# A change to a kernel

A Trainium2 kernel in Tile. Each change is traced through the code before it is run; then its result is given, and at the end why.

## The reference

~~~python
import math
import jax, jax.numpy as jnp
from jax import lax
import numpy as np
D_MODEL = 1024
BATCH = 1
SEQ = 2048
DEPTH = 1
HEAD_DIM = 64
CONV_WIDTH = D_MODEL // 2
CONV_GROUPS = CONV_WIDTH // HEAD_DIM
CONV_K = 3
LRU_WIDTH = D_MODEL
LRU_HEADS = LRU_WIDTH // HEAD_DIM
LRU_CONV_K = 4
LRU_C = 8.0
MIX_WIDTH = CONV_WIDTH + LRU_WIDTH
IN_COLS = 3 * CONV_WIDTH + 2 * LRU_WIDTH
D_FF = 4 * D_MODEL
EPS = 1e-6
kernel_name = "hymba_style_shortconv_rglru_block"
def rmsnorm(x, g):
    xf = x.astype(jnp.float32)
    y = xf * lax.rsqrt(jnp.mean(xf * xf, axis=-1, keepdims=True) + EPS)
    return (y * g.astype(jnp.float32)).astype(x.dtype)
def causal_dwconv(x, w):
    k_len = w.shape[0]
    s = x.shape[1]
    xp = jnp.pad(x, ((0, 0), (k_len - 1, 0), (0, 0)))
    y = w[0] * xp[:, 0:s]
    for k in range(1, k_len):
        y = y + w[k] * xp[:, k:k + s]
    return y
def block_diag_linear(x, w, b):
    bt, s, _ = x.shape
    xh = x.reshape(bt, s, LRU_HEADS, HEAD_DIM)
    y = jnp.einsum('bshi,hij->bshj', xh, w).reshape(bt, s, LRU_WIDTH)
    return y + b
def rg_lru(x, w_a, b_a, w_x, b_x, lam):
    r = jax.nn.sigmoid(block_diag_linear(x, w_a, b_a).astype(jnp.float32))
    i = jax.nn.sigmoid(block_diag_linear(x, w_x, b_x).astype(jnp.float32))
    log_a = -LRU_C * r * jax.nn.softplus(-lam.astype(jnp.float32))
    a = jnp.exp(log_a)
    mult = jnp.sqrt(-jnp.expm1(2.0 * log_a))
    bx = mult * (i * x.astype(jnp.float32))
    def combine(lhs, rhs):
        a1, b1 = lhs
        a2, b2 = rhs
        return a1 * a2, a2 * b1 + b2
    _, h = lax.associative_scan(combine, (a, bx), axis=1)
    return h.astype(x.dtype)
def setup_inputs(seed: int = 0) -> dict:
    key = jax.random.key(seed)
    ks = jax.random.split(key, 20)
    L = DEPTH
    nrm = jax.random.normal
    x = nrm(ks[0], (BATCH, SEQ, D_MODEL), jnp.float32)
    norm_mix_g = 1.0 + 0.02 * nrm(ks[1], (L, D_MODEL), jnp.float32)
    w_in = nrm(ks[2], (L, D_MODEL, IN_COLS), jnp.float32) * D_MODEL ** -0.5
    conv_w = nrm(ks[3], (L, CONV_K, CONV_WIDTH), jnp.float32) * CONV_K ** -0.5
    rnn_conv_w = nrm(ks[4], (L, LRU_CONV_K, LRU_WIDTH), jnp.float32) * LRU_CONV_K ** -0.5
    rnn_conv_b = 0.01 * nrm(ks[5], (L, LRU_WIDTH), jnp.float32)
    w_a = nrm(ks[6], (L, LRU_HEADS, HEAD_DIM, HEAD_DIM), jnp.float32) * HEAD_DIM ** -0.5
    b_a = 0.01 * nrm(ks[7], (L, LRU_WIDTH), jnp.float32)
    w_x = nrm(ks[8], (L, LRU_HEADS, HEAD_DIM, HEAD_DIM), jnp.float32) * HEAD_DIM ** -0.5
    b_x = 0.01 * nrm(ks[9], (L, LRU_WIDTH), jnp.float32)
    a_c = jax.random.uniform(ks[10], (L, LRU_WIDTH), jnp.float32, 0.9, 0.999)
    s = a_c ** (1.0 / LRU_C)
    lru_lambda = jnp.log(s) - jnp.log1p(-s)
    g_norm_conv = 1.0 + 0.02 * nrm(ks[11], (L, CONV_WIDTH), jnp.float32)
    g_norm_rnn = 1.0 + 0.02 * nrm(ks[12], (L, LRU_WIDTH), jnp.float32)
    w_out = nrm(ks[13], (L, MIX_WIDTH, D_MODEL), jnp.float32) * MIX_WIDTH ** -0.5
    norm_mlp_g = 1.0 + 0.02 * nrm(ks[14], (L, D_MODEL), jnp.float32)
    w_mlp_in = nrm(ks[15], (L, D_MODEL, D_FF), jnp.float32) * D_MODEL ** -0.5
    w_mlp_out = nrm(ks[16], (L, D_FF, D_MODEL), jnp.float32) * D_FF ** -0.5
    final_norm_g = 1.0 + 0.02 * nrm(ks[17], (D_MODEL,), jnp.float32)
    return {"x": x, "norm_mix_g": norm_mix_g, "w_in": w_in, "conv_w": conv_w,
            "rnn_conv_w": rnn_conv_w, "rnn_conv_b": rnn_conv_b,
            "w_a": w_a, "b_a": b_a, "w_x": w_x, "b_x": b_x,
            "lru_lambda": lru_lambda, "g_norm_conv": g_norm_conv,
            "g_norm_rnn": g_norm_rnn, "w_out": w_out, "norm_mlp_g": norm_mlp_g,
            "w_mlp_in": w_mlp_in, "w_mlp_out": w_mlp_out,
            "final_norm_g": final_norm_g}
def reference(x, norm_mix_g, w_in, conv_w, rnn_conv_w, rnn_conv_b, w_a, b_a,
              w_x, b_x, lru_lambda, g_norm_conv, g_norm_rnn, w_out,
              norm_mlp_g, w_mlp_in, w_mlp_out, final_norm_g):
    split_pts = [CONV_WIDTH, 2 * CONV_WIDTH, 3 * CONV_WIDTH,
                 3 * CONV_WIDTH + LRU_WIDTH]
    for l in range(DEPTH):
        h = rmsnorm(x, norm_mix_g[l])
        u = jnp.einsum('bsd,dc->bsc', h, w_in[l])
        gate_b, gate_c, v, x_r, g = jnp.split(u, split_pts, axis=-1)
        y_conv = gate_b * causal_dwconv(gate_c * v, conv_w[l])
        xr = causal_dwconv(x_r, rnn_conv_w[l]) + rnn_conv_b[l]
        y_rnn = rg_lru(xr, w_a[l], b_a[l], w_x[l], b_x[l], lru_lambda[l])
        y_rnn = y_rnn * jax.nn.gelu(g)
        y = jnp.concatenate([rmsnorm(y_conv, g_norm_conv[l]),
                             rmsnorm(y_rnn, g_norm_rnn[l])], axis=-1)
        x = x + jnp.einsum('bsc,cd->bsd', y, w_out[l])
        h = rmsnorm(x, norm_mlp_g[l])
        z = jnp.square(jax.nn.relu(jnp.einsum('bsd,df->bsf', h, w_mlp_in[l])))
        x = x + jnp.einsum('bsf,fd->bsd', z, w_mlp_out[l])
    return rmsnorm(x, final_norm_g)
_drawn_inputs = setup_inputs
def setup_inputs(seed=0):
    import zlib
    import numpy as np
    out = dict(_drawn_inputs(seed))
    spreads = {}
    factors = {'b_a': 28.086,
     'b_x': 21.869,
     'g_norm_conv': 82.129,
     'g_norm_rnn': 62.939,
     'norm_mlp_g': 13.776,
     'final_norm_g': 23.358}
    for name, (base, spread) in spreads.items():
        noise = np.random.default_rng([zlib.crc32(name.encode()), seed]).standard_normal(out[name].shape)
        drawn = base * np.exp(spread * noise) if base else spread * noise
        out[name] = __import__('jax').numpy.asarray(drawn.astype(out[name].dtype))
    for name, factor in factors.items():
        out[name] = (out[name] * factor).astype(out[name].dtype)
    return out
~~~

## The kernel

This version passes the check below. Parts that the changes do not touch are left out, as marked.

~~~python
from contextlib import ExitStack, nullcontext
import concourse.bass as bass
import concourse.tile as tile
from concourse import mybir
from concourse._compat import with_exitstack
from concourse.masks import make_identity
F32 = mybir.dt.float32
F32R = mybir.dt.float32r
AF = mybir.ActivationFunctionType
ALU = mybir.AluOpType
MUL, ADD, SUB, MAX = ALU.mult, ALU.add, ALU.subtract, ALU.max
P = 128
SEQ = 2048
D = 1024
KD = D // P
TB = 512
NB = SEQ // TB
NT = TB // P
# ... lines 19 to 21 left out
DFF = 4096
NS = DFF // 512
EPS = 1e-6
# ... lines 25 to 27 left out
AHEAD = 1
# ... lines 29 to 34 left out
ORDER = (1, 2, 6, 5, 7, 3, 4)
# ... lines 36 to 42 left out
ROWS = [
    ("norm_mix_g", 8),
    ("conv_w", 12),
    ("rnn_conv_w", 32),
    ("rnn_conv_b", 8),
    ("b_a", 8),
    ("b_x", 8),
# ... lines 50 to 55 stand in the diff
    ctx: ExitStack,
    tc: tile.TileContext,
# ... lines 58 to 64 stand in the diff
    x_t,
    params,
    gate_w,
    out,
):
    nc = tc.nc
    V = nc.vector
    x = x[0]
    w_out = w_out[0]
    w1 = w_mlp_in
    w2 = w_mlp_out[0]
    outf = out[0]
    cp = ctx.enter_context(tc.tile_pool(name="cp", bufs=1))
# ... lines 78 to 83 left out
    dp = ctx.enter_context(
        tc.tile_pool(name="dp", bufs=2, space=bass.MemoryType.DRAM)
# ... lines 86 to 91 left out
    def temp(name, shape=(P, 2, TB), dt=F32):
        return tp.tile(list(shape), dt, tag="t", name=name)
    def wtile(name, shape=(P, 2, TB), dt=F32):
        return wp.tile(list(shape), dt, tag="w", name=name)
    def psum(name, shape=(P, 2, TB)):
        return psp.tile(list(shape), F32, tag="ps", name=name)
    def wide(name, extra=0):
        return xp.tile([P, 2, 2 * TB + extra], F32, tag="x", name=name)
    def duo(name, shape):
        t = xp.tile([P, 2] + list(shape[1:]), F32, tag="x", name=name)
        return [t[:, 0], t[:, 1]]
# ... lines 103 to 105 left out
    def small(name):
        return sp.tile([P, NT], F32, tag=name, name=name)
    def pair(name):
        return sp.tile([P, 2 * NT], F32, tag=name, name=name)
    def load(dst, src):
        queued[0] = nc.sync.dma_start(dst, src).ins
    def spill(nm, t, queue=None):
        d = dp.tile(list(t.shape), F32, name="d_" + nm)
        (queue or nc.sync).dma_start(d, t)
        return d
# ... lines 116 to 119 left out
    def refill(nm, d, new=None):
        t = (new or temp)(nm, tuple(d.shape))
        nc.sync.dma_start(t, d)
        return t
# ... lines 124 to 129 left out
    units = []
    for n in SEQUENCE:
        f0, c0, f1, c1 = GROUPS[n]
        units.append((f0, halves(w_in, c0), WSHAPE, n))
        units.append((f1, halves(w_in, c1), WSHAPE, n))
# ... lines 135 to 141 stand in the diff
    kept = {}
    rawkept = {}
    cursor = [0]
    def round_off(hi, src, lo):
        nc.scalar.copy(hi, src)
        latest[0] = V.tensor_tensor(lo, src, hi.bitcast(F32), SUB).ins
# ... lines 148 to 156 left out
    def load_unit(u):
        if u < len(units) and u not in raws and u not in splits:
            nm, srcs, shape, _ = units[u]
            tiles = []
            for s in srcs:
                r = wtile("raw", shape)
                load(r, s)
                tiles.append(r)
            raws[u] = tiles
    def split_unit(u):
        if u >= len(units) or u in splits:
            return
        load_unit(u)
        rs = raws.pop(u)
        note_split(u, rs, [split_new(r, wtile, "w") for r in rs])
# ... lines 172 to 183 left out
    def take(nm, ahead=AHEAD):
# ... lines 185 to 210 left out
        ps = psum("ps_" + nm[0])
        for ks in (range(4), range(4, KD)):
# ... lines 213 to 219 left out
        pl = passes(y, w)
        for i, (ys, ws) in enumerate(pl):
# ... lines 222 to 229 left out
    ident = cp.tile([P, P], F32, name="ident")
# ... lines 231 to 234 left out
    xt = {}
    xtt = {}
    def x_rows(b, th, dh):
        r0 = b * TB + th * 256
# ... lines 239 to 242 left out
        for th in ths:
# ... lines 244 to 250 left out
    def x_half(b, t, dh):
        return xt[b, t // 2, dh][:, t % 2, :]
    def gain(src):
        g = temp("gain", (P, D))
        load(g, src[None, :].broadcast_to([P, D]))
        return g
    off = {}
    o = 0
    for nm, n in ROWS:
        off[nm] = o
        o += n
    prm = cp.tile([P, o], F32, name="prm")
    def par(nm, i):
        return prm[:, off[nm] + i : off[nm] + i + 1]
# ... lines 265 to 271 left out
    for k0, k1 in PIECES:
        sl = slice(k0 % 2, k0 % 2 + k1 - k0)
        load(xtt[0, k0 // 2][:, sl], x_t[0, k0 // 2][:, sl])
        sl = slice(k0 % 4, k0 % 4 + k1 - k0)
# ... lines 276 to 280 left out
    def rstd_of(dst, v, n):
        new = small if n <= NT else pair
        a, s, q = (new("rs_%s%d" % (c, n > NT))[:, :n] for c in "asq")
        V.tensor_scalar(a, v, 1.0 / D, EPS, MUL, ADD)
        root = nc.scalar.activation(s, a, AF.Sqrt)
# ... lines 286 to 291 left out
        V.tensor_scalar(q, q, -0.5, 1.5, MUL, ADD)
        V.tensor_mul(dst, s, q)
        return root.ins
    def root_of(dst, a):
        s = small("rs_s")[:, 0:1]
        q = small("rs_q")[:, 0:1]
        nc.scalar.activation(s, a, AF.Sqrt)
        V.reciprocal(s, s)
        V.scalar_tensor_tensor(q, s, a, s, MUL, MUL)
# ... lines 301 to 319 stand in the diff
        V.tensor_add(s2[0], s2[0], s2[1])
        return rstd_of(rs, s2[0], n)
    def diagonal(rs, n):
        diag = temp("diag", (P, 2, n, P), F32R)
        hi = sp.tile([P, n], F32R, tag="rs_hi", name="rs_hi")
        lo = sp.tile([P, n], F32, tag="rs_lo", name="rs_lo")
        V.tensor_copy(hi, rs)
        V.tensor_tensor(lo, rs, hi.bitcast(F32), SUB)
        for i, part in enumerate((hi.bitcast(F32), lo)):
# ... lines 329 to 334 left out
    def spread(rs, n, diag=None, ps=None):
# ... lines 336 to 339 left out
        for i in range(2):
            part = diag[:, i].rearrange("p n q -> p (n q)")
# ... lines 342 to 346 left out
    class Rows:
        def __init__(self, b, rs):
            self.b = b
            self.rs = rs
            self.s2 = [small("s2_%d" % i) for i in range(2)]
            self.raw = {}
        def fetch(self, ns=range(4)):
            for n in ns:
                self.raw[n] = temp("xq")
                load(self.raw[n], x_rows(self.b, n // 2, n % 2))
        def part(self, n):
            th, dh = n // 2, n % 2
            if n not in self.raw:
                self.fetch((n,))
            r = self.raw.pop(n)
            for k in range(2):
                c = 2 * th + k
                nc.scalar.activation(
                    r[:, k], r[:, k], AF.Square, accum_out=self.s2[dh][:, c : c + 1]
                )
        def factors(self):
            return norm_rows(self.s2, NT, self.rs)
# ... lines 369 to 387 left out
        for _ in range(WARM):
# ... lines 389 to 408 left out
        cursor[0] = 2
# ... lines 410 to 427 left out
        nc.scalar.activation(l_u, l_abs, AF.Exp, scale=-1.0)
# ... lines 429 to 447 left out
    class Lru:
        def __init__(self, c, new=temp):
            self.c = c
            self.j = c % 2
            self.new = new
# ... lines 453 to 490 left out
        def scan(self, behind=None, after=None):
# ... lines 492 to 503 left out
            V.scalar_tensor_tensor(v, v, 2.0, v, ADD, MUL)
            if behind:
                with tc.issue_after(last):
                    root = nc.scalar.activation(v, v, AF.Sqrt, scale=-1.0)
            else:
                root = nc.scalar.activation(v, v, AF.Sqrt, scale=-1.0)
            V.tensor_mul(gi, gi, v)
            V.tensor_tensor_scan(v, r, gi, state[:, c, :], MUL, ADD)
# ... lines 512 to 520 stand in the diff
        if acc is None:
            return q
        V.tensor_add(acc, acc, q)
        return acc
# ... lines 525 to 528 left out
    def load_gate(pr, raw=None):
# ... lines 530 to 547 left out
    def conv_short(pr, cv):
# ... lines 549 to 551 left out
        for j in range(2):
            c = c0 + j
            V.tensor_scalar(u[:, j, :], cv[:, j, 0 : 2 * TB], par("conv_w", c), None, MUL)
            for k in range(1, 3):
                V.scalar_tensor_tensor(
                    u[:, j, :],
                    cv[:, j, k : k + 2 * TB],
                    par("conv_w", 4 * k + c),
                    u[:, j, :],
                    MUL,
                    ADD,
# ... lines 563 to 573 stand in the diff
                q = temp("q", (P, 2 * TB))
                self.acc["A"] = add_sq(self.acc["A"], u[:, j, :], q)
                self.ys["A"].append(spill("yA", u[:, j, :], nc.gpsimd))
    class Late:
        def __init__(self, mix, u0, u1, g, gw):
            self.mix, self.u0, self.u1, self.g, self.gw = mix, u0, u1, g, gw
        def gate(self):
            self.u1.gate(self.gw)
        def scan(self, after=None):
            self.mix.out(self.u0, self.g)
            self.u1.scan(after=after)
        def out(self):
            self.mix.out(self.u1, self.g)
    def refill_u(d):
        return refill("u", d, lambda nm, shape: wide(nm))
    class Stats:
        def __init__(self, acc, n, nm):
            self.acc, self.n, self.nm = acc, n, nm
            self.ps = psum("sps", (P, 2 * NT))
        def sums(self, ts):
            for t in ts:
                nc.tensor.matmul(
                    self.ps[:, t : t + 1],
                    self.acc[:, t * P : t * P + P],
                    ones_r[:, 0:1].bitcast(F32),
                    start=True,
                    stop=True,
                )
        def rows(self):
            ss = pair("ys_" + self.nm)
            V.tensor_scalar(ss, self.ps, float(D) / self.n, None, MUL)
            r = pair("yr_" + self.nm)
            rstd_of(r, ss, 2 * NT)
            return [r[:, :NT], r[:, NT:]]
    def stats(acc, n, nm):
        st = Stats(acc, n, nm)
# ... lines 610 to 621 left out
    def fetch_y(ys, pr, blk):
        y = temp("y")
        for j in range(2):
            load(y[:, j, :], ys[2 * pr + j][:, blk * TB : blk * TB + TB])
        return y
    def weight_sums(a11, a12, a21, a22, tt=None):
        tt = V.tensor_tensor
        tt(a11, a11, a21, SUB)
        tt(a21, a21, a22, ADD)
        tt(a22, a22, a11, SUB)
        tt(a12, a12, a22, SUB)
        return {7: a11, 5: a21, 6: a22, 3: a12}
    def keep_sums(n):
        for i, t in weight_sums(*rawkept.pop(n)).items():
            kept[n, i] = spill("wk", t, nc.gpsimd)
    def split_sums(k):
# ... lines 638 to 643 stand in the diff
        nxt = [Rows(2 + k, rs_next[:, k, :]) for k in range(2)]
        us = {}
        R = temp("R")
        R2 = None
        def over(t, blk):
            return t[:, blk : blk + 1, :].broadcast_to([P, 2, TB])
        def both(nm, drain, blks=range(2), w=None):
            w = w or take(nm)
            for blk in blks:
                drain(blk, col_products(nm, w, h[blk]))
            return w
        def around(nm, drain, steps):
            w = both(nm, drain, (0,))
# ... lines 657 to 662 left out
            both(nm, drain, (1,), w)
# ... lines 664 to 667 left out
        for n in SEQUENCE:
            if n < 4:
# ... lines 670 to 733 left out
                if pr:
                    wg = both("g%d" % pr, drain_g, (0,), take("g%d" % pr, 1 + pr // 3))
                u1.conv(xin)
                last = latest[0]
                if pr == 3:
                    keep_sums(n)
                    rA = stats(mix.acc["A"], 512, "A")
# ... lines 741 to 744 left out
                if pr == 3:
                    ysA = conv_operands(fetched)
                if pr:
                    u0.gate(gw)
                    root = u0.scan((lambda: gelu(1)) if pr == 3 else None)
                late = Late(mix, u0, u1, g, gw)
                if pr < 3:
                    with tc.issue_after(last), tc.issue_after(split_kept):
                        keep_sums(n)
                continue
            if n < 6:
                pr = n - 4
                if R2 is None:
                    R2 = temp("R2")
                    nc.scalar.activation(R2, R, AF.Square)
                gc = wide("gc")
# ... lines 761 to 780 left out
            else:
                for pr in range(2):
                    u = refill_u(us[pr])
                    around(
                        "b%d" % pr, lambda blk, ps: V.tensor_mul(block(u, blk), ps, block(u, blk)), late
                    )
                    if late:
                        late.out()
# ... lines 789 to 794 stand in the diff
                    late.gate()
                ysA.append(split_y(y, "g_norm_conv", 2))
                late.scan(rounded[0])
            if t == 1:
                late.out()
        return mix, rA, ysA, between
    class In:
        def __init__(self, n):
            self.n = n
            self.ready = {}
        def fetch(self, i):
            self.ready[i] = [wtile("wr", WSHAPE, F32R) for _ in range(2)]
            for t, d in zip(self.ready[i], kept.pop((self.n, i))):
                nc.gpsimd.dma_start(t, d)
        def multiply(self, i, H):
            block_product(self, self.ready.pop(i), i, H, "in")
# ... lines 811 to 823 left out
        pl = passes(w, H[i])
# ... lines 825 to 835 left out
    class InLru(In):
        def drain(self, i):
# ... lines 838 to 860 left out
    class InConv(In):
        def drain(self, i):
# ... lines 863 to 881 left out
    class InGate(In):
        def drain(self, i):
# ... lines 884 to 904 left out
            elif i == 3:
                gated(self.u0, 1, plus(block(self.t, 1), self.w))
            elif i == 4:
                gated(self.u1, 0, self.x)
    def mixers_blocks(H, more):
        G = [InLru(n) for n in range(4)] + [InConv(n) for n in (4, 5)] + [InGate(6)]
        two = SEQUENCE[:2]
        seq = [(n, i) for n in two for i in ORDER[:2]]
# ... lines 913 to 919 stand in the diff
                p.units[1].conv(p.xin)
            elif k == 1:
                p.units[0].scan()
            elif k == 2:
                p.units[1].gate(p.gw)
                mix.out(p.units[0], p.g)
            elif k == 3:
# ... lines 927 to 930 left out
        for n in range(len(seq)):
# ... lines 932 to 940 left out
            G[s].drain(i)
# ... lines 942 to 974 left out
    class Up:
        def __init__(self, s):
            self.s = s
            self.ready = {}
            self.out = {}
        def load(self, fs=range(2)):
            for f in fs:
                pair = duo("w1", WSHAPE)
                for h in range(2):
                    load(pair[h], w1[self.s, f, h])
                if f == 0:
                    self.a11, self.a12 = pair
                else:
                    self.a21, self.a22 = pair
        def sums(self, i):
            tt = V.tensor_tensor
            if i == 6:
                self.s3 = wtile("s3", WSHAPE)
                tt(self.s3, self.a11, self.a21, SUB)
                tt(self.a21, self.a21, self.a22, ADD)
                self.s2 = self.a11
                tt(self.s2, self.a21, self.a11, SUB)
            if i == 3:
                tt(self.a12, self.a12, self.s2, SUB)
        def prepare(self, i):
            src = {1: "a11", 2: "a12", 6: "s2", 5: "a21", 7: "s3", 3: "a12", 4: "a22"}[i]
            self.ready[i] = split_new(getattr(self, src), wtile, "w")
        def multiply(self, i, H):
            block_product(self, self.ready.pop(i), i, H, "up")
        def drain(self, i, Z):
# ... lines 1005 to 1048 left out
    def w2_quarters(a):
        v = w2[512 * a : 512 * a + 512, :].rearrange("(f j p) (e n) -> f e p j n", p=P, f=2, e=2)
        return {11: v[0, 0], 21: v[1, 0], 12: v[0, 1], 22: v[1, 1]}
    W2 = {}
    W2raw = []
    def w2_load(job):
        a, p = job // 2, job % 2
        v = w2[512 * a : 512 * a + 512, :].rearrange("(f j p) n -> j p f n", p=P, f=2)[p]
        W2raw[:] = [wtile("w2", (P, D)) for _ in range(2)]
# ... lines 1058 to 1065 stand in the diff
        tt(b12, b12, b11, SUB)
        tt(b11, b11, b22, ADD)
# ... lines 1068 to 1098 stand in the diff
                elif i == 2:
                    self.y = ps
                else:
                    self.v = ps
            ps = {2: "y", 5: "v", 3: "v"}.get(i, "x")
            ps = getattr(self, ps)
            pl = passes(z, w)
            for t in ts:
                for p in range(2):
                    for n, (zs, ws) in enumerate(pl):
                        nc.tensor.matmul(
                            ps[t // 2][:, t % 2, :],
# ... lines 1111 to 1138 stand in the diff
            nc.scalar.activation(sq, x_half(b, t, i), AF.Square, accum_out=ss[:, i : i + 1])
    def finish_tile(b, t, gfin):
        rs = small("rs")[:, 0:1]
        ss = small("ss")
        finish_squares(b, t, ss, range(2))
        V.tensor_add(ss[:, 0:1], ss[:, 0:1], ss[:, 1:2])
        rstd_of(rs, ss[:, 0:1], 1)
        r0 = b * TB + t * P
        for i, sl in enumerate(HALF):
            xv = x_half(b, t, i)
            V.scalar_tensor_tensor(xv, xv, rs, gfin[:, sl], MUL, MUL)
            nc.gpsimd.dma_start(outf[r0 : r0 + P, sl], xv)
    def end_tile(b, t, gfin, ss, final):
        rs = small("rs")[:, 0:1]
# ... lines 1153 to 1155 left out
        r0 = b * TB + t * P
# ... lines 1157 to 1168 left out
    def add_rows(b, t, po, r):
        for dh in range(2):
            xv = x_half(b, t, dh)
            V.scalar_tensor_tensor(xv, po[:, dh], r[b % 2][:, t : t + 1], xv, MUL, ADD)
    def w_out_conv(b, ys, ws, r, between):
        for t in range(NT):
            po = psum("po")
            for pr in range(2):
                for j in range(2):
                    mm_rows(po, ys[pr], ws[pr], j, t, pr == 0 and j == 0, pr == 1 and j == 1)
            add_rows(b, t, po, r)
            between(t)
    class OutRows:
        def __init__(self, b, ys, prs):
            self.b = b
            self.ys = ys
            self.prs = prs
            self.po = [None] * NT
            self.y = {}
            self.raw = {}
        def fetch(self, n):
            self.raw[n] = fetch_y(self.ys, self.prs[n], self.b % 2)
        def split(self, n):
            self.y[n] = split_y(self.raw.pop(n), "g_norm_rnn", 2 * self.prs[n])
        def multiply(self, n, t, w):
            if n == 0:
# ... lines 1195 to 1223 stand in the diff
        def __init__(self):
            self.H = {}
        def set(self, i, hi, lo):
            self.H[i] = (hi, lo)
        def first_two(self, i, src):
            if i not in self.H:
                w = hp.tile([P, 2, 4, TB], F32R, tag="h", name="H%d" % i)
                self.w = w
                self.set(i, lambda k: w[:, 0, k], lambda k: w[:, 1, k])
                self.q = 0
            q = self.q
            ks = slice(2 * q, 2 * q + 2)
            round_off(self.w[:, 0, ks], src, self.w[:, 1, ks])
            self.q += 1
# ... lines 1238 to 1245 left out
        def put(self, hl, src, sl=slice(None)):
# ... lines 1247 to 1258 left out
    keep_x = {}
    for b in range(0, NB, 2):
        more = b + 2 < NB
        if b == 0:
            mix, rA, ysA, between = mixers_plain(h)
        else:
            with tc.manual_schedule(engines={nc.tensor.engine}):
                mix, rA, ysA, between = mixers_blocks(ops.H, finish_operands)
        ops = Operands()
        ups = [Up(s) for s in range(NS)]
        with tc.manual_schedule(engines={nc.tensor.engine}):
            load_x(b)
            ahead = 0 if b else 1
            ws = [take("oA0", ahead), take("oA1", ahead)]
            nextA = []
            def during(t):
                if t == 0:
                    nextA[:] = [fetch_y(mix.ys["A"], q, 1) for q in range(2)]
                    if not b:
                        ysA.append(split_y(nextA[0], "g_norm_conv", 0))
                between(t, nextA[1])
                if t == 0 and b:
                    ysA.extend(conv_operands(nextA))
# ... lines 1282 to 1351 stand in the diff
                V.tensor_tensor(t1, raw1[q][:, :, sl], t1, SUB)
                V.tensor_tensor(t2[q][:, :, sl], raw1[2 + q][:, :, sl], t1, SUB)
                V.tensor_tensor(raw0[2 + q][:, :, sl], raw0[2 + q][:, :, sl], t2[q][:, :, sl], SUB)
            if t == 0:
                his[6], his[5] = ops.begin(6), ops.begin(5)
            ops.put(his[6], t2, sl)
            ops.put(his[5], raw0[:2], sl)
        with tc.manual_schedule(engines={nc.tensor.engine}):
            Z = {}
            seq = [(s, i) for s in range(3) for i in ORDER[:2]]
# ... lines 1362 to 1371 stand in the diff
                    ups[s].prepare(i)
                    if i in (3, 4) and s + 2 < NS:
                        if s:
                            ups[s + 2].load((i - 3,))
                        else:
                            ups[i - 2].load((1,))
                m = n + SUMS1
                if 0 <= m < len(seq):
# ... lines 1380 to 1386 left out
                s, i = seq[n]
                ups[s].multiply(i, ops.H)
                if s == NS - 1 and i in (5, 7, 3, 4):
                    down.fetch(*dseq[(5, 7, 3, 4).index(i)], Z)
                if s == NS - 1 and i == 3:
                    down.prepare(*dseq[1], temp)
                ups[s].drain(i, Z)
                if more and 6 < n < 54 and n % 3 == 1:
# ... lines 1395 to 1405 stand in the diff
                if n == 5:
                    ops.put(ops.begin(3), raw1[2:])
                if n == 6:
                    ops.put(ops.begin(4), raw0[2:])
                if s == NS - 1 and i == 3:
                    down.prepare(*dseq[0])
            R = None
            for n in range(len(dseq) - (0 if more else 2)):
# ... lines 1414 to 1421 left out
                if a == NS - 1:
                    down.drain(i)
                if a == 2 and i in (1, 6, 5, 4):
                    bb, dh = {1: (b, 0), 6: (b, 1), 5: (b + 1, 1), 4: (b + 1, 0)}[i]
# ... lines 1426 to 1471 left out
        if not more:
# ... lines 1473 to 1475 left out
            ):
                done = None
                for t in order:
                    for i, a in dseq[-2:]:
                        down.multiply(i, a, (t,))
# ... lines 1481 to 1487 stand in the diff
                    done = end_tile(b + 1, t, gfin, ends[t], t == order[-1])
                for part in done:
                    part()
        if more:
            finish(b + 1)
            ops = ops2
            def finish_operands(n):
                if n == 0:
                    ops.put(ops.begin(7), r1[:2])
                if n == 1:
                    ops.put(ops.begin(3), r1[2:])
                if n == 2:
                    ops.put(ops.begin(4), r0[2:])
# ... lines 1501 to 1507 stand in the diff
    import numpy as _np
    a = {n: _np.asarray(inputs[n]) for n in _INS}
    a["x_t"] = a["x"][0].reshape(NB, TB, 4, 2, P).transpose(0, 2, 4, 3, 1)
    a["w_in"] = a["w_in"][0].reshape(2, 4, P, -1, 256).transpose(3, 0, 2, 1, 4)
    a["w_mlp_in"] = a["w_mlp_in"][0].reshape(2, 4, P, NS, 2, 256).transpose(3, 4, 0, 2, 1, 5)
    rows = {n: a[n].reshape(-1, P) for n, _ in ROWS}
    rows["b_x"] = _np.roll(rows["b_x"], 64, axis=1)
    a["params"] = _np.concatenate([rows[n] for n, _ in ROWS]).T
# ... lines 1516 to 1523 left out
def kernel(**inputs):
# ... lines 1525 to 1532 left out
    for name in _ARGS:
        a = _np.ascontiguousarray(laid[name])
        arrays[f"in_{name}_dram"] = a
        args.append(nc.dram_tensor(f"in_{name}_dram", a.shape, _mybir.dt.from_np(a.dtype), kind="ExternalInput").ap())
    for i, (shape, dtype) in enumerate(_OUTS):
        dt = _mybir.dt.from_np(_np.dtype(dtype))
        args.append(nc.dram_tensor(f"out_{i}_dram", shape, dt, kind="ExternalOutput").ap())
# ... lines 1540 to 1543 left out
~~~

## The check

Each version is built for the chip and then run in the instruction-level simulator with its race detector on. The run must end, and the outputs must be finite and agree with the reference within bounds. A version can fail by a data race, a semaphore race, a deadlock, NaN or inf, wrong values, a read of memory that it has not written, or a refusal by the build. The simulator fills memory that was never written with NaN and refuses most reads of bytes that still belong to an earlier tile. Tile gives a tile its slot at its first write; tiles of one tag take their slots in the order in which the code first writes them, while other ready work may be reordered; a deadlock over slots is found when the kernel is built.

## Change 1, to the kernel above

~~~diff
--- before.py
+++ after.py
@@ -50,6 +50,7 @@
     ("lru_lambda", 8),
     ("g_norm_conv", 4),
     ("g_norm_rnn", 8),
+    ("norm_mlp_g", 8),
 ]
 @with_exitstack
 def block_kernel(
@@ -58,7 +59,6 @@
     x,
     w_in,
     w_out,
-    norm_mlp_g,
     w_mlp_in,
     w_mlp_out,
     final_norm_g,
@@ -135,7 +135,7 @@
     for b in range(0, NB, 2):
         for pr in range(2):
             units.append(("oA%d" % pr, rows_of(w_out, 256 * pr), (P, 1, D), None))
-        for pr in (0, 1, 2, 3, 0, 1):
+        for pr in () if b else (0, 1, 2, 3, 0, 1):
             units.append(("oB%d" % pr, rows_of(w_out, 512 + 256 * pr), (P, 1, D), None))
     raws = {}
     splits = {}
@@ -301,19 +301,6 @@
         V.tensor_scalar(q, q, -0.5, 1.5, MUL, ADD)
         V.tensor_mul(dst, s, q)
     HALF = [slice(0, 512), slice(512, D)]
-    def norm_tile(b, t, g):
-        ss = small("ss")
-        rs = small("rs")[:, 0:1]
-        xs = temp("xs")
-        for i in range(2):
-            nc.scalar.activation(
-                xs[:, i, :], x_half(b, t, i), AF.Square, accum_out=ss[:, i : i + 1]
-            )
-        V.tensor_add(ss[:, 0:1], ss[:, 0:1], ss[:, 1:2])
-        root = rstd_of(rs, ss[:, 0:1], 1)
-        for i, sl in enumerate(HALF):
-            V.scalar_tensor_tensor(xs[:, i, :], x_half(b, t, i), rs, g[:, sl], MUL, MUL)
-        return xs, root
     def norm_rows(s2, n, rs=None):
         if rs is None:
             rs = small("rs_x")[:, :n]
@@ -512,9 +499,11 @@
             nc.gpsimd.tensor_copy(state[:, c, :], v[:, 2 * TB - 1 : 2 * TB])
             self.v, self.y = v, gi
             return root.ins
-        def out(self, g, acc):
+        def out(self, g, acc, scaled):
             V.tensor_mul(self.y, self.v, g[:, self.j, :])
             acc = add_sq(acc, self.y, self.v)
+            if scaled:
+                nc.scalar.activation(self.y, self.y, AF.Copy, scale=par("g_norm_rnn", self.c))
             return spill("y", self.y, nc.scalar), acc
     def add_sq(acc, y, q):
         nc.scalar.activation(q, y, AF.Square)
@@ -563,11 +552,12 @@
                 )
         return u
     class Mix:
-        def __init__(self):
+        def __init__(self, scaled=False):
+            self.scaled = scaled
             self.acc = {"A": None, "B": None}
             self.ys = {"A": [], "B": []}
         def out(self, u, g):
-            y, self.acc["B"] = u.out(g, self.acc["B"])
+            y, self.acc["B"] = u.out(g, self.acc["B"], self.scaled)
             self.ys["B"].append(y)
         def conv(self, u):
             for j in range(2):
@@ -638,6 +628,18 @@
         key = (SEQUENCE[k // 4], (7, 5, 6, 3)[k % 4])
         t = refill("wk", kept[key])
         kept[key] = [spill_r("ws", r, nc.gpsimd) for r in split_new(t, temp, "w")]
+    WO = {}
+    def out_rows(pr, j):
+        r0 = 512 + 256 * pr + P * j
+        return w_out[r0 : r0 + P, :]
+    def out_load(job):
+        a, j = job // 2, job % 2
+        ts = [temp("wo", (P, D)) for _ in range(2)]
+        for f in range(2):
+            load(ts[f], out_rows(a + 2 * f, j))
+        return ts
+    def out_sums(job, ts):
+        quarter_sums(WO, job // 2, job % 2, ts)
     def mixers_plain(h):
         mix = Mix()
         late = None
@@ -789,6 +791,9 @@
                         late = None
                     mix.conv(u)
             keep_sums(n)
+            if n >= 4 or n == 1:
+                job = {4: 0, 1: 1, 5: 2, 6: 3}[n]
+                out_sums(job, out_load(job))
         def between(t, y):
             if t == 0:
                 with tc.issue_after(root):
@@ -913,7 +918,7 @@
         seq += [(n, i) for n in two for i in ORDER[2:]]
         seq += [(n, i) for n in SEQUENCE[2:] for i in ORDER]
         behind = {b: a for a, b in zip(SEQUENCE, SEQUENCE[1:]) if a < 4}
-        mix = Mix()
+        mix = Mix(True)
         def step(p, k):
             if k == 0:
                 p.units[0].gate(p.gw)
@@ -1058,8 +1063,8 @@
         for f in range(2):
             load(W2raw[f], v[:, f])
     def w2_sums(job):
-        a, p = job // 2, job % 2
-        ts = W2raw
+        quarter_sums(W2, job // 2, job % 2, W2raw)
+    def quarter_sums(kept, a, p, ts):
         tt = V.tensor_tensor
         b11, b21, b12, b22 = (t[:, e * TB : e * TB + TB] for e in range(2) for t in ts)
         tt(b22, b22, b12, SUB)
@@ -1068,31 +1073,28 @@
         tt(b21, b21, b11, SUB)
         for i, t in ((7, b22), (5, b12), (6, b11), (4, b21)):
             if p == 0:
-                W2[a, i] = dp.tile([P, 2, TB], F32, name="d_w2")
-            nc.gpsimd.dma_start(W2[a, i][:, p], t)
-    class Down:
-        def __init__(self, b):
+                kept[a, i] = dp.tile([P, 2, TB], F32, name="d_w2")
+            nc.gpsimd.dma_start(kept[a, i][:, p], t)
+    class Pairs:
+        def __init__(self, b, n):
             self.b = b
+            self.n = n
             self.z = {}
             self.w = {}
             self.ready = {}
-        def fetch(self, i, a, Z):
-            self.z[i, a] = refill("z", Z[a, i])
-            if a % 2 == 0:
-                self.w[i, a], self.w[i, a + 1] = duo("w2", (P, 2, TB))
-            t = self.w[i, a]
-            if i in (1, 2, 3):
-                load(t, w2_quarters(a)[{1: 11, 2: 21, 3: 22}[i]])
-            else:
-                load(t, W2[a, i])
-        def prepare(self, i, a, new=wtile):
+            self.seq = [(i, a) for i in ORDER for a in range(n)]
+        def split(self, i, a, new=wtile):
             self.ready[i, a] = (
                 split_new(self.z.pop((i, a)), new, "z"),
                 split_new(self.w.pop((i, a)), new, "w"),
             )
+        def weight(self, i, a, src):
+            if a % 2 == 0:
+                self.w[i, a], self.w[i, a + 1] = duo("w2", (P, 2, TB))
+            load(self.w[i, a], src)
         def multiply(self, i, a, ts=range(NT)):
             z, w = self.ready[i, a]
-            if a == 0 and i in (1, 2, 5):
+            if a == 0 and i in (1, 2, 5) and ts[0] == 0:
                 ps = [psum("dn") for _ in range(2)]
                 if i == 1:
                     self.x = ps
@@ -1111,28 +1113,83 @@
                             zs[:, p, t * P : (t + 1) * P],
                             ws[:, p, :],
                             start=i in (1, 2, 5) and a == 0 and p == 0 and n == 0,
-                            stop=a == NS - 1 and p == 1 and n == len(pl) - 1,
+                            stop=a == self.n - 1 and p == 1 and n == len(pl) - 1,
                             skip_group_check=i not in (1, 2, 5),
                         )
-        def drain(self, i):
-            b = self.b
-            def add(b, dh, ps):
-                for th in range(2):
-                    V.tensor_add(xt[b, th, dh], ps[th], xt[b, th, dh])
-            if i == 1:
-                add(b, 0, self.x)
-            elif i == 2:
-                add(b, 0, self.y)
-            elif i == 6:
-                add(b, 1, self.x)
-            elif i == 5:
-                add(b + 1, 1, self.v)
-            elif i == 7:
-                add(b + 1, 1, self.x)
-            elif i == 3:
-                add(b, 1, self.v)
-            elif i == 4:
-                add(b + 1, 0, self.x)
+        def add(self, k, dh, ps, t):
+            xv = x_half(self.b + k, t, dh)
+            V.scalar_tensor_tensor(
+                xv, ps[t // 2][:, t % 2], self.r[k][:, t : t + 1], xv, MUL, ADD
+            )
+        def drain(self, i, ts=range(NT)):
+            k, dh, ps = {
+                1: (0, 0, "x"),
+                2: (0, 0, "y"),
+                6: (0, 1, "x"),
+                5: (1, 1, "v"),
+                7: (1, 1, "x"),
+                3: (0, 1, "v"),
+                4: (1, 0, "x"),
+            }[i]
+            for t in ts:
+                self.add(k, dh, getattr(self, ps), t)
+    class Down(Pairs):
+        def __init__(self, b):
+            super().__init__(b, NS)
+        def fetch(self, i, a, Z):
+            self.z[i, a] = refill("z", Z[a, i])
+            if i in (1, 2, 3):
+                self.weight(i, a, w2_quarters(a)[{1: 11, 2: 21, 3: 22}[i]])
+            else:
+                self.weight(i, a, W2[a, i])
+        def prepare(self, i, a, new=wtile):
+            self.split(i, a, new)
+    class Rnn(Pairs):
+        def __init__(self, b, ys):
+            super().__init__(b, 2)
+            self.ys = ys
+            self.q = {}
+        def fetch(self, i, a):
+            for f, k in {1: [(0, 0)], 2: [(1, 0)], 6: [(0, 1), (1, 1)], 4: [(1, 1)]}.get(i, ()):
+                self.q[f, k, a] = fetch_y(self.ys, a + 2 * f, k)
+            if i in (1, 2, 3):
+                f, e = {1: (0, 0), 2: (1, 0), 3: (1, 1)}[i]
+                r0 = 512 + 256 * (a + 2 * f)
+                v = w_out[r0 : r0 + 256, e * TB : e * TB + TB]
+                self.weight(i, a, v.rearrange("(j p) n -> p j n", p=P))
+            else:
+                self.weight(i, a, WO[a, i])
+        def prepare(self, i, a):
+            q = {(f, k): self.q.get((f, k, a)) for f in range(2) for k in range(2)}
+            tt = V.tensor_tensor
+            if i == 6:
+                tt(q[1, 1], q[0, 1], q[1, 1], ADD)
+                tt(q[0, 1], q[0, 0], q[0, 1], SUB)
+                tt(q[0, 0], q[1, 1], q[0, 0], SUB)
+            if i == 3:
+                tt(q[1, 0], q[1, 0], q[0, 0], SUB)
+            f, k = {1: (0, 0), 2: (1, 0), 6: (0, 0), 5: (1, 1), 7: (0, 1), 3: (1, 0), 4: (1, 1)}[i]
+            self.z[i, a] = q[f, k]
+            self.split(i, a)
+    class Squares:
+        def __init__(self, b):
+            self.b = b
+            self.ss = [small("s2_%d" % i) for i in range(2)]
+        def part(self, t, dhs=range(2)):
+            for i in dhs:
+                sq = temp("sq", (P, TB))
+                nc.scalar.activation(
+                    sq, x_half(self.b, t, i), AF.Square, accum_out=self.ss[i][:, t : t + 1]
+                )
+        def factors(self):
+            r = small("r2")
+            V.tensor_add(self.ss[0], self.ss[0], self.ss[1])
+            V.tensor_scalar(self.ss[0], self.ss[0], 1.0 / D, EPS, MUL, ADD)
+            V.reciprocal(r, self.ss[0])
+            return r
+    def keep_rows(b, th):
+        for dh in range(2):
+            keep_x[b, th, dh] = spill("x2", xt[b, th, dh], nc.gpsimd)
     def finish_squares(b, t, ss, dhs):
         for i in dhs:
             sq = temp("sq", (P, TB))
@@ -1195,29 +1252,33 @@
                 self.po[t] = psum("po")
             for j in range(2):
                 mm_rows(self.po[t], self.y[n], w, j, t, n == 0 and j == 0, n == 3 and j == 1)
-        def end(self, ws, r, after):
-            b = self.b
-            gmlp = gain(norm_mlp_g[0])
-            xs = []
+        def end(self, ws, r, sq, after):
             for t in range(NT):
                 for n in (2, 3):
                     self.multiply(n, t, ws[n - 2])
-                add_rows(b, t, self.po[t], r)
-                x_n, root = norm_tile(b, t, gmlp)
-                xs.append(x_n)
+                add_rows(self.b, t, self.po[t], r)
+                sq.part(t)
                 if t % 2:
-                    for dh in range(2):
-                        keep_x[b, t // 2, dh] = spill("x2", xt[b, t // 2, dh], nc.gpsimd)
-                if t > 1:
-                    with tc.issue_after(root):
-                        after(t - 2, xs[t - 2])
-            return xs
-    def turn(xs, t, r):
+                    keep_rows(self.b, t // 2)
+                if t:
+                    after(t - 1)
+    def turn(b, t, r):
         ps = psum("tps", (P, KD, P))
         for k in range(KD):
-            nc.tensor.transpose(ps[:, k, :], xs[:, k // 4, k % 4 * P : (k % 4 + 1) * P], ident)
+            xv = x_half(b, t, k // 4)
+            nc.tensor.transpose(ps[:, k, :], xv[:, k % 4 * P : (k % 4 + 1) * P], ident)
+        sl = slice(t * P, (t + 1) * P)
         for q in range(4):
-            nc.scalar.copy(r[q][:, :, t * P : (t + 1) * P], ps[:, 2 * q : 2 * q + 2, :])
+            ks = slice(2 * q, 2 * q + 2)
+            if q % 2:
+                c = off["norm_mlp_g"]
+                g = prm[:, c + 2 * q : c + 2 * q + 2]
+                V.tensor_mul(r[q][:, :, sl], ps[:, ks, :], g[:, :, None].broadcast_to([P, 2, P]))
+            else:
+                for k in (2 * q, 2 * q + 1):
+                    nc.scalar.activation(
+                        r[q][:, k % 2, sl], ps[:, k, :], AF.Copy, scale=par("norm_mlp_g", k)
+                    )
     def conv_operands(ys):
         return [split_y(y, "g_norm_conv", 2 * pr) for pr, y in enumerate(ys)]
     class Operands:
@@ -1282,70 +1343,101 @@
                 if t == 2:
                     load_unit(cursor[0])
             w_out_conv(b, ysA[:2], ws, rA, during)
-            rows = [OutRows(b, mix.ys["B"], (0, 1, 2, 3)), OutRows(b + 1, mix.ys["B"], (2, 3, 0, 1))]
             load_x(b + 1)
-            def during(t):
-                if t == 0:
-                    split_unit(cursor[0])
-                    rows[0].fetch(0)
-                if t == 1:
-                    load_unit(cursor[0] + 1)
-                    rows[0].fetch(1)
-                if t == 2:
-                    rows[0].split(0)
-            w_out_conv(b + 1, ysA[2:], ws, rA, during)
-            for n in range(2):
-                w = take("oB%d" % n, 1)
-                rows[0].fetch(2 + n)
-                if n:
-                    rows[0].split(1)
-                for t in range(NT):
-                    rows[0].multiply(n, t, w)
-                    if n == 0 and t == 1:
+            sqs = [Squares(b + k) for k in range(2)]
+            if b:
+                rnn = Rnn(b, mix.ys["B"])
+                def during(t):
+                    rnn.fetch(*rnn.seq[t])
+                    if t > 1:
+                        rnn.prepare(*rnn.seq[t - 2])
+                w_out_conv(b + 1, ysA[2:], ws, rA, during)
+                for n in range(12):
+                    if n + 4 < 14:
+                        rnn.fetch(*rnn.seq[n + 4])
+                    rnn.prepare(*rnn.seq[n + 2])
+                    i, a = rnn.seq[n]
+                    rnn.multiply(i, a)
+                    if n == 0:
                         st = Stats(mix.acc["B"], D, "B")
-                        st.sums(range(NT))
-                    if n == 0 and t == 2:
-                        st.sums(range(NT, 2 * NT))
-                    if n == 0 and t == 2:
-                        rB = st.rows()
-            for n in (2, 3):
-                rows[0].split(n)
-            ws = [take("oB2", 1), take("oB3", 0)]
-            for n in range(2):
-                rows[1].fetch(n)
-            rows[1].split(0)
-            xs = rows[0].end(ws, rB, lambda t, xs: None)
-            rows[1].split(1)
-            raw0 = [temp("raw0") for _ in range(4)]
-            load_unit(cursor[0])
-            rows[1].multiply(0, 0, ws[0])
-            rows[1].multiply(0, 1, ws[0])
-            turn(xs[0], 0, raw0)
-            rows[1].multiply(1, 0, ws[1])
-            turn(xs[1], 1, raw0)
-            rows[1].fetch(2)
-            split_unit(cursor[0])
-            load_unit(cursor[0] + 1)
-            rows[1].multiply(1, 1, ws[1])
-            for t in (2, 3):
-                turn(xs[t], t, raw0)
-                rows[1].multiply(0, t, ws[0])
-            rows[1].fetch(3)
-            for t in (2, 3):
-                rows[1].multiply(1, t, ws[1])
-            ws = [take("oB%d" % n, 0) for n in range(2)]
-            for n in (2, 3):
-                rows[1].split(n)
-            for i in (1, 2):
-                for q in range(2):
-                    ops.first_two(i, raw0[2 * i - 2 + q])
+                        st.sums(range(2 * NT))
+                        rnn.r = st.rows()
+                    if a:
+                        rnn.drain(i)
+                        if i in (2, 7, 3):
+                            k, dh = {2: (0, 0), 7: (1, 1), 3: (0, 1)}[i]
+                            for t in range(NT):
+                                sqs[k].part(t, (dh,))
+                raw0 = [temp("raw0") for _ in range(4)]
+                for th in range(2):
+                    keep_rows(b, th)
+            else:
+                rows = [OutRows(k, mix.ys["B"], ps) for k, ps in enumerate(((0, 1, 2, 3), (2, 3, 0, 1)))]
+                def during(t):
+                    if t == 0:
+                        split_unit(cursor[0])
+                        rows[0].fetch(0)
+                    if t == 1:
+                        load_unit(cursor[0] + 1)
+                        rows[0].fetch(1)
+                    if t == 2:
+                        rows[0].split(0)
+                w_out_conv(b + 1, ysA[2:], ws, rA, during)
+                for n in range(2):
+                    w = take("oB%d" % n, 1)
+                    rows[0].fetch(2 + n)
+                    if n:
+                        rows[0].split(1)
+                    for t in range(NT):
+                        rows[0].multiply(n, t, w)
+                        if n == 0 and t == 1:
+                            st = Stats(mix.acc["B"], D, "B")
+                            st.sums(range(NT))
+                        if n == 0 and t == 2:
+                            st.sums(range(NT, 2 * NT))
+                        if n == 0 and t == 2:
+                            rB = st.rows()
+                for n in (2, 3):
+                    rows[0].split(n)
+                ws = [take("oB2", 1), take("oB3", 0)]
+                for n in range(2):
+                    rows[1].fetch(n)
+                rows[1].split(0)
+                rows[0].end(ws, rB, sqs[0], lambda t: None)
+                rows[1].split(1)
+                raw0 = [temp("raw0") for _ in range(4)]
+                load_unit(cursor[0])
+                rows[1].multiply(0, 0, ws[0])
+                rows[1].multiply(0, 1, ws[0])
+                turn(b, 0, raw0)
+                rows[1].multiply(1, 0, ws[1])
+                turn(b, 1, raw0)
+                rows[1].fetch(2)
+                split_unit(cursor[0])
+                load_unit(cursor[0] + 1)
+                rows[1].multiply(1, 1, ws[1])
+                for t in (2, 3):
+                    turn(b, t, raw0)
+                    rows[1].multiply(0, t, ws[0])
+                rows[1].fetch(3)
+                for t in (2, 3):
+                    rows[1].multiply(1, t, ws[1])
+                ws = [take("oB%d" % n, 0) for n in range(2)]
+                for n in (2, 3):
+                    rows[1].split(n)
+            def first_operands():
+                for i in (1, 2):
+                    for q in range(2):
+                        ops.first_two(i, raw0[2 * i - 2 + q])
+            if not b:
+                first_operands()
             with tc.issue_after(queued[0]):
                 ups[0].load((0,))
         raw1 = [temp("raw1") for _ in range(4)]
         t2 = [wtile("T2") for _ in range(2)]
         his = {}
-        def rest(t, xs):
-            turn(xs, t, raw1)
+        def rest(t):
+            turn(b + 1, t, raw1)
             sl = slice(t * P, (t + 1) * P)
             for q in range(2):
                 t1 = raw0[q][:, :, sl]
@@ -1362,10 +1454,25 @@
             seq += [(s, i) for s in range(3) for i in ORDER[2:]]
             seq += [(s, i) for s in range(3, NS) for i in ORDER]
             down = Down(b)
-            dseq = [(i, a) for i in ORDER for a in range(NS)]
+            dseq = down.seq
             for n in range(-LEAD1, len(seq)):
                 if n == 0:
-                    xs = rows[1].end(ws, rB, rest)[2:]
+                    if b:
+                        for c in range(8):
+                            a, t = c // 4, c % 4
+                            rnn.multiply(4, a, (t,))
+                            if a:
+                                rnn.drain(4, (t,))
+                            if c < 4:
+                                turn(b, c, raw0)
+                            if c == 3:
+                                first_operands()
+                        for t in range(NT):
+                            sqs[1].part(t, (0,))
+                        for th in range(2):
+                            keep_rows(b + 1, th)
+                    else:
+                        rows[1].end(ws, rB, sqs[1], rest)
                 m = n + LEAD1
                 if m < len(seq):
                     s, i = seq[m]
@@ -1395,11 +1502,11 @@
                     w2_load((n + 1) // 3 - 2)
                 if more and n > 7 and n % 3 == 2:
                     w2_sums(n // 3 - 2)
-                if n == 0:
-                    rest(2, xs[0])
-                if n == 1:
-                    rest(3, xs[1])
-                if n == 3:
+                if n in ((0, 1, 2, 3) if b else (0,)):
+                    rest(n if b else 3)
+                if n == 8:
+                    down.r = [q.factors() for q in sqs]
+                if n == (4 if b else 3):
                     for q in range(2):
                         V.tensor_tensor(raw1[q], raw1[2 + q], raw1[q], SUB)
                     ops.put(ops.begin(7), raw1[:2])
@@ -1481,7 +1588,7 @@
                     if done:
                         done[0]()
                     xv = x_half(b + 1, t, 0)
-                    V.tensor_add(xv, down.x[t // 2][:, t % 2], xv)
+                    down.drain(4, (t,))
                     finish_squares(b + 1, t, ends[t], (0,))
                     if done:
                         done[1]()
@@ -1501,7 +1608,7 @@
 _INS = ["x", "norm_mix_g", "w_in", "conv_w", "rnn_conv_w", "rnn_conv_b", "w_a", "b_a",
         "w_x", "b_x", "lru_lambda", "g_norm_conv", "g_norm_rnn", "w_out", "norm_mlp_g",
         "w_mlp_in", "w_mlp_out", "final_norm_g"]
-_ARGS = ["x", "w_in", "w_out", "norm_mlp_g", "w_mlp_in", "w_mlp_out", "final_norm_g",
+_ARGS = ["x", "w_in", "w_out", "w_mlp_in", "w_mlp_out", "final_norm_g",
          "x_t", "params", "gate_w"]
 _OUTS = [((1, 2048, 1024), "float32")]
 def _lay_out(inputs):
~~~

### Trace

1. Hunks in order.
 - `ROWS` gains `("norm_mlp_g", 8)`: `prm` grows by 8 columns (32 bytes per partition), and the kernel argument goes.
 - `units`: the `oB` units go for b=2.
 - `norm_tile` goes.
 - `Lru.out` and `Mix` gain `scaled`, an in-place ScalarE Copy of `self.y`.
 - `WO`, `out_rows`, `out_load`, `out_sums`: temps in tag "t", DRAM tiles from `dp`.
 - `mixers_plain`: an `out_sums` call at the loop's foot.
 - `mixers_blocks`: `Mix(True)`.
 - `w2_sums` becomes `quarter_sums(kept, a, p, ts)`.
 - `Down` becomes `Pairs`/`Down`/`Rnn`: tag "x" duos, `dn` PSUM tiles.
 - `Squares` and `keep_rows`: small tags `s2_0`, `s2_1`, `r2`.
 - `OutRows.end` and `turn`: raw rows are transposed, and the gain is applied on the way out of PSUM.
 - Main loop: an Rnn path for b=2, later `rest` calls, `down.r` at n == 8.
 - `_ARGS` loses `norm_mlp_g`.

2. Arguments. The signature and `_ARGS` both drop `norm_mlp_g` between `w_out` and `w_mlp_in`, so positions agree. `_lay_out` builds rows from `a[n].reshape(-1, P) for n, _ in ROWS`, and `_INS` still holds the name. 1024/128 = 8 rows, which matches.

3. Is dropping the norm factor before the squared relu right? h = x·g·s with s = rsqrt(mean+EPS). relu(h w)² scales by s² per token, and `factors` forms `reciprocal(ss/D+EPS)` = s². `Pairs.add` multiplies by `self.r[k][:, t : t + 1]`, per token, on the output rows. The seven-product sums are linear in each output row. Every drain targets one row block, so the scale factors out.

4. Are all `Squares` columns written before `factors`?
 - For b=0, `sq.part(t)` covers both halves for t=0..3.
 - For b=2, (0,0) comes after i=2, (1,1) after i=7, (0,1) after i=3 at n=11, and (1,0) in the n == 0 block.
 - `factors` runs at n == 8, so all are written by then.
 - Completeness of the rows: (b,0) receives 1 and 2; (b+1,1) receives 5 then 7; (b,1) receives 6 then 3; (b+1,0) receives 4. Each square follows its last drain.

5. `turn`. `ps` holds 8·128 fp32 = two banks. ScalarE reads k=0,1 while VectorE reads k=2,3 of the same bank: a collision? The Trainium skill's PSUM page says two engines reading one bank and quadrant together collide. Tile tracks same-bank accesses of two engines within one tensor and serializes them, so the pair is ordered. The `tensor_mul` has one PSUM input; `g` is an SBUF broadcast of columns 2q and 2q+1, the correct two.

6. Rnn operands. `seq` is (1,0),(1,1),(2,0),(2,1),(6,0)…(4,1), 14 entries. `during` fetches indices 0..3 and prepares 0 and 1. The loop fetches n+4 (n up to 9) and prepares n+2 (2..13).
 - At n=2, `prepare(6,0)` needs q[0,0], q[0,1], q[1,1]; they were fetched at indices 0 and 4. It forms q11=A21+A22, q01=A11−A21, q00=S1−A11.
 - i=3 forms A12−S2.
 - i=4 refetches (1,1) at n=8 and n=9, after S1 was split at n=4 and n=5. Consistent.

7. PSUM in the Rnn loop. Each `dn` tile is 4096 bytes per partition, two banks; `x` takes two tiles (four banks). At n=0 `Stats` takes one more and releases it after `rows`. `y` takes two at n=2, and `v` follows `y` at n=6. In the n == 0 block of the up loop `v` is drained, leaving room for `tps` beside `x`. Each accumulation uses its own bank, with `start` once per bank.

8. `raw0` overwrites. `rest(t)` writes `raw0[q]` in place. For b=2 `first_operands` runs at c == 3 in the n == 0 block, before `rest(0)`. H6 and H5 are filled through n=3 and first used at n=6 and n=7. H7 is put at n=4 and used at n=8. In order.

9. Who writes `WO` before `Rnn.fetch` reads it? `Rnn.fetch` for i in (6,5,7,4) calls `self.weight(i, a, WO[a, i])`, which loads the full [P, 2, TB]. The only writer is `quarter_sums(WO, job // 2, job % 2, ts)`. It creates the DRAM tile when `p == 0` and writes only `kept[a, i][:, p]`. So full coverage needs:
 - job 0: (a=0,p=0)
 - job 1: (a=0,p=1)
 - job 2: (a=1,p=0)
 - job 3: (a=1,p=1)

10. Which jobs run? The call stands at the foot of `for n in SEQUENCE:`, after `keep_sums(n)`: `if n >= 4 or n == 1:` with `{4: 0, 1: 1, 5: 2, 6: 3}[n]`. The same loop opens with `if n < 4:`, and that branch ends:
 `late = Late(mix, u0, u1, g, gw)`, `if pr < 3:` … `keep_sums(n)`, then `continue`.
 The `continue` is at the branch's own indentation, not under `pr < 3`.
 - First kind of trip, n=4: falls past the branch; job 0 runs.
 - n=1: enters the branch and leaves by `continue`; the foot is not reached.
 - n=5 and n=6: jobs 2 and 3 run.

11. Could n=1 reach the foot through the omitted lines 670 to 733? The foot's unconditional `keep_sums(n)` does `rawkept.pop(n)`. The `n < 4` branch already pops for `pr < 3`, and again separately for `pr == 3`. A trip doing both would pop a missing key. `if n < 6: pr = n - 4` after the `continue` also presumes n ≥ 4. The printed structure therefore excludes n=1 from the foot. No other printed or changed line calls `out_sums`, and unchanged lines cannot know the new name.

12. Consequence. Job 1 never runs, so `WO[0, i][:, 1]` for i = 7, 5, 6, 4 is a DRAM half never written. For b=2, n=0 runs `rnn.fetch(6, 0)`, which loads `WO[0, 6]` whole: half p=1 is unwritten and holds the NaN fill. `prepare(6, 0)` splits it and `multiply(6, 0)` feeds `ws[:, 1, :]` into `x`. The dependency tracker has no write of that half to order against. This happens on every schedule.

13. Remaining places. `Lru.out` scales `self.y` after `add_sq` has read it, so the statistics stay unscaled; the spill follows the scale. `down.drain(4, (t,))` replaces the same add with the factor. `load_unit` and `split_unit` are guarded against `u >= len(units)`. The slot counts of tags "t" and "w" are left out, so a slot total cannot be formed.

14. Weighing. The algebra and the order of the new path hold where printed. One fault is certain: the `n == 1` job lies behind a `continue`, leaving half of four DRAM tiles unwritten before they are loaded. The forecast is a read of never-written memory in the second pair of blocks. NaN in the outputs is the same fault seen later; a slot deadlock at build is possible but not shown.

Verdict before the run: it reads memory that it has not written, or goes out of bounds (chance of passing: 7 in 100).

### Result

The version produced NaN or inf.

~~~text
NonfiniteError: d_w2_989 has 65536 nan elements, 50%
~~~

## Trying a fix

Steps 10 to 12 found it: job 1 sits behind the `continue`. The 65536 NaN elements, 50% of `d_w2_989`, are 128 · 512, one `[:, p]` half of a `[P, 2, TB]` tile. Job 1 must run; the n=4 foot, with job 0's slots, suits best.

~~~diff
--- before.py
+++ after.py
@@ -792,6 +792,5 @@
                     mix.conv(u)
             keep_sums(n)
-            if n >= 4 or n == 1:
-                job = {4: 0, 1: 1, 5: 2, 6: 3}[n]
+            for job in {4: (0, 1), 5: (2,), 6: (3,)}[n]:
                 out_sums(job, out_load(job))
         def between(t, y):
~~~

Jobs 0 and 1 now both run at the n=4 foot, so every `WO` tile gets both halves, the first half creating it. Job 1 takes two more temporaries of tag "t" after job 0's pair, which can be released once its writes end, so the peak need not grow. What remains is a fault that the NaN hid: a race, or wrong values in the `Rnn` path. The printed algebra agrees there. Chance of passing: 85 in 100.

The patched version passed the check.

The run confirms the patch: both `p` halves are written before `Rnn.fetch` loads `WO`, though the patched version was not run on a chip. It cures the fault by running the missing writes. It gives up job 1's place in the n=1 trip, so two jobs now share the n=4 trip. The branch's end, before `continue`, is another place only if the n=4 trip comes before the n=1 trip, since job 0 creates the tiles that job 1 fills; the order of `SEQUENCE` and the slot room stand in left-out lines.

## Why change 1 failed

A buffer filled in pieces is whole only if the call for each piece is reached before the load of the whole. That follows from the code, since `quarter_sums` writes only `kept[a, i][:, p]`, and the check's NaN fill exposes it. Before the change, the second pair of blocks used the rows of `w_out` themselves, loaded through the `oB` units, with no sums kept in a DRAM tile between. A chip would be harmed too: by the code, half of each of the four tiles `WO[0, i]` is whatever DRAM held, and it enters the matmul (not run).

The trace in hindsight. The forecast named the right fault, though the run reported it as NaN and not as a read of unwritten memory. Steps 9 to 12 decided it, and they hold: one half per call, job 1 behind the `continue`, and the whole tile loaded by `rnn.fetch(6, 0)`.

Step 14 gave NaN "in the outputs" as the same fault seen later; the message names the DRAM tile itself. Step 11 inferred past left-out lines, and the pass of the patched version agrees with it: its table has no entry for n=1, so a trip with n=1 at the foot would have raised a `KeyError`. That pass also settles the slot doubt of steps 13 and 14 for the patched version, which adds one more pair of `wo` temps, and the NaN shows that the failing version was built.

To carry over. When a change fills a buffer in pieces from calls placed inside a loop, list the piece that each trip writes and check that no `continue` or condition on the way to the call skips one before a load of the whole buffer.
